# A change to a kernel

A Trainium2 kernel in raw Bass. Each change is traced through the code before it is run; then its result is given, and at the end why.

## The inputs

From the reference program:

~~~python
D_MODEL = 1024
BATCH = 1
SEQ = 512
DEPTH = 2
HEAD_DIM_ATTN = 64
N_HEADS_SB = 8
N_HEADS_DIL = 8
WIDTH_SB = N_HEADS_SB * HEAD_DIM_ATTN
WIDTH_DIL = N_HEADS_DIL * HEAD_DIM_ATTN
ATTN_WIDTH = WIDTH_SB + WIDTH_DIL
DIL_CONFIGS = ((128, 1), (512, 4), (2048, 16))
Q_BLOCK = 128
NUM_BUCKETS = 32
MAX_DISTANCE = 2048
N_HEADS_MLSTM = 8
HEAD_DIM_MLSTM = D_MODEL // N_HEADS_MLSTM
MLSTM_WIDTH = N_HEADS_MLSTM * HEAD_DIM_MLSTM
MLSTM_CHUNK = 128
CONV_WIDTH = 4
FORGET_BIAS_LO = 3.0
FORGET_BIAS_HI = 6.0
D_FF = 2816
N_EVEN = (DEPTH + 1) // 2
N_ODD = DEPTH // 2
EPS = 1e-6
RMS_EPS = 1e-6
LN_EPS = 1e-5
MIX_WIDTH = D_MODEL
POOL_WIDTH = MIX_WIDTH // 2
POOL_WINDOWS = (2, 4, 8, 16)
POOL_GROUPS = len(POOL_WINDOWS)
POOL_GROUP_DIM = POOL_WIDTH // POOL_GROUPS
SSM_WIDTH = MIX_WIDTH - POOL_WIDTH
SSM_GROUP_DIM = 16
SSM_GROUPS = SSM_WIDTH // SSM_GROUP_DIM
SSM_STATE = 64
DT_MIN = 0.001
DT_MAX = 0.1
CONV_CHANNELS = D_MODEL
CONV_KERNEL = 31
N_EVEN_2 = (DEPTH + 1) // 2
def setup_inputs(seed=0):
    out = dict(first_inputs(seed))
    for name, value in second_inputs(seed + 1).items():
        if name != "x":
            out[name + "_2"] = value
    return out
def setup_inputs(seed=0):
    import zlib
    import numpy as np
    out = dict(_drawn_inputs(seed))
    spreads = {}
    factors = {'mlstm_head_g': 21.919,
     'even_norm_2': 3.741,
     'pool_scale_2': 7.115,
     'ssm_log_dt_2': 41.688,
     'ssm_a_re_2': 64.0,
     'ssm_a_im_2': 37.752,
     'ssm_b_re_2': 55.376,
     'ssm_b_im_2': 50.432,
     'ssm_c_re_2': 54.648,
     'ssm_c_im_2': 51.72,
     'odd_norm_2': 4.361,
     'conv_b_2': 22.722,
     'conv_ln_g_2': 18.569,
     'conv_ln_b_2': 51.012}
    for name, (base, spread) in spreads.items():
        noise = np.random.default_rng([zlib.crc32(name.encode()), seed]).standard_normal(out[name].shape)
        drawn = base * np.exp(spread * noise) if base else spread * noise
        out[name] = jnp.asarray(drawn.astype(out[name].dtype))
    for name, factor in factors.items():
        out[name] = (out[name] * factor).astype(out[name].dtype)
    return out
~~~

## The kernel

This version passes the check below. Parts that the changes do not touch are left out, as marked.

~~~python
from contextlib import ExitStack
import numpy as np
import concourse.bass as bass
from concourse import mybir
F32 = mybir.dt.float32
F32R = mybir.dt.float32r
ALU = mybir.AluOpType
ACT = mybir.ActivationFunctionType
AX = mybir.AxisListType
P = 128
T = 512
D = 1024
KD = D // P
FF = 2816
KF = FF // P
DN = (8, 8, 6)
NB_BUCKETS = 32
RING = 4
SLOT = KD * P
HEADS = 8
EPS_RMS = 1e-6
EPS_LN = 1e-5
CONV_K = 31
PAD = CONV_K - 1
POOL_TAPS = 7
MCONV_K = 4
NSTATE_T = 16
TWO_PI = 6.2831845
ROUND = 12582912.0
NEG = -1e30
STRIP_W = 5 * P
OFF = (0, 512, 896, 1152)
PACKED = 1280
SECTIONS = []
for _name, _kinds in (("ffn0", "f"), ("attn", "a"), ("ffn1", "f"), ("ffn2", "f"), ("mlstm", "m"),
                      ("ffn3", "f"), ("even", "e"), ("odd", "o")):
    SECTIONS += {
# ... lines 38 to 43 left out
BLK, TILE = {}, {}
_b = _t = 0
for _name, _n in SECTIONS:
    BLK[_name], TILE[_name] = _b, _t
    _b += _n
    _t += KD if _name.endswith(("dn", "glu")) else _n
NBLK = dict(SECTIONS)
BLOCKS = _b
SPLIT = {}
_c = 0
for _name, _n in (("ffn0", 8), ("attn", 8), ("ffn1", 8), ("ffn2", 8), ("mlstm", 8), ("ffn3", 8), ("even", 8),
                  ("glu", 4), ("even.y", 8), ("odd", 8), ("odd.y", 8), ("final", 8)):
    SPLIT[_name] = _c
    _c += _n
TNO = {}
_c = 0
for _name, _n in SPLIT.items():
    TNO[_name] = _c
    _c += 0 if _name.startswith("ffn") else 4 if _name == "glu" else 8
NORMS = ["ffn0.pre", "ffn0.post", "attn.pre", "attn.post", "ffn1.pre", "ffn1.post", "ffn2.pre", "ffn2.post",
         "mlstm.pre", "mlstm.post", "ffn3.pre", "ffn3.post", "even.pre", "odd.pre", "odd.ln", "final"]
ACC = {n: i for i, n in enumerate(n for n in NORMS if n != "odd.ln")}
ACC_STEPS = KD + 1
PRE = [n for n in NORMS if not n.endswith(("post", "ln"))]
VEC = {}
# ... lines 69 to 74 left out
NVEC = _c
GCOL = {"ffn0.pre": 0, "ffn0.post": 8, "attn.pre": 16, "attn.post": 24, "ffn1.pre": 32, "ffn1.post": 40,
        "ffn2.pre": 48, "ffn2.post": 56, "mlstm.pre": 64, "mlstm.post": 72, "ffn3.pre": 80, "ffn3.post": 88,
        "even.pre": VEC["even_norm"], "odd.pre": VEC["odd_norm"], "final": VEC["final_norm"]}
C_ID, C_TRI, C_ONE, C_INV = 0, P, 2 * P, 3 * P
NCONST = C_INV + 64
def skewed(scratch):
    w = HEADS * STRIP_W
    return bass.AP(tensor=scratch.tensor, offset=scratch.offset + P - 1,
                   ap=[[w - 1, P], [STRIP_W, HEADS], [1, T]])
def build(nc, x_in, weights, vecs, consts, rel_bias, buckets, w_gates, pool_w, bst, cst, scratch, out):
    ctx = ExitStack()
    with ctx:
        def sem(name):
            return ctx.enter_context(nc.semaphore(name))
        def chunks(ap, n=None):
            return ap.rearrange("p (a n) -> p a n", n=n or T)
        def at(buf, i):
            return buf[:, bass.ds(i, 1), :].rearrange("p a n -> p (a n)")
        base = (nc.sbuf_base + 31) // 32 * 32
        X, XH, XL, HF, MIX = 0, 4096, 8192, 12288, 16384
        RAW = MIX + 24576
        WH, WL = RAW + RING * SLOT, RAW + RING * SLOT + 2 * SLOT
        REST = WL + 2 * SLOT
        def place(name, col, cols, dtype=F32):
            return nc.alloc_sbuf_tensor_at(name + "_sb", [P, cols], dtype, offset=base + 4 * col)
# ... lines 101 to 108 left out
        mix = place("mix", MIX, 24576)
        hh = chunks(place("hh", MIX, KF * T, F32R)[:, :])
        hl = chunks(place("hl", MIX + KF * T, KF * T, F32R)[:, :])
        raw = chunks(place("raw", RAW, RING * SLOT)[:, :], SLOT)
        wh = chunks(place("wh", WH, 2 * SLOT, F32R)[:, :], SLOT)
        wl = chunks(place("wl", WL, 2 * SLOT, F32R)[:, :], SLOT)
        wh_f, hh_f = wh.bitcast(F32), hh.bitcast(F32)
        rest = [REST]
        def sb(name, cols):
            rest[0] += cols
            return place(name, rest[0] - cols, cols)
# ... lines 120 to 124 left out
        small = sb("small", 320)
        wg = sb("wg", KD * 2 * HEADS)
        pw = sb("pw", T)
        sg = hf[:, 0:2, :]
# ... lines 129 to 134 left out
        def region(start, n):
            return mix[:, start:start + n]
# ... lines 137 to 139 left out
        vd = chunks(region(10240, 4 * T))
        strip = chunks(region(12288, HEADS * T))
        mqk = chunks(region(0, 16 * T))
        mv = region(8192, 4 * D).rearrange("p (a n) -> p a n", n=D)
# ... lines 144 to 151 left out
        banks = ctx.enter_context(nc.psum_tensor("banks", [P, 8, T], F32))
# ... lines 153 to 173 left out
        prep = sem("prep")
        prep_act = sem("prep_act")
        prep_pe = sem("prep_pe")
        strip_line = sem("strip_line")
# ... lines 178 to 275 left out
        POSTS = ["ffn0", "attn", "ffn1", "ffn2", "mlstm", "ffn3"]
        FREE0 = 4
        def g_of(name, c):
            col = GCOL[name] + c
            return vec[:, col:col + 1]
        def high_part(act, name, s, k=0):
            if isinstance(k, int) and BLK[name] + k + s + 2 >= BLOCKS:
                return
            act.wait_ge(w_loaded[(s + 2) % RING], 16 * (BLK[name] // RING + (s + 2) // RING + 1) + 4 * k)
            act.wait_ge(blocks_done, BLK[name] + s + 1 + k)
            act.activation(wh[:, s % 2, :], raw[:, (s + 2) % RING, :], ACT.Copy).then_inc(w_hi, 1)
        def low_part(pool, name, s, k=0):
            if isinstance(k, int) and BLK[name] + k + s + 2 >= BLOCKS:
                return
            pool.wait_ge(w_hi, BLK[name] + s + 3 + k)
            pool.tensor_tensor(wl[:, s % 2, :], raw[:, (s + 2) % RING, :], wh_f[:, s % 2, :],
                               ALU.subtract).then_inc(w_split, 1)
        def first_parts(eng, low):
            for s in range(2):
                if low:
                    eng.wait_ge(w_hi, s + 1)
                    eng.tensor_tensor(wl[:, s, :], raw[:, s, :], wh_f[:, s, :], ALU.subtract).then_inc(w_split, 1)
                else:
                    eng.wait_ge(w_loaded[s], 16)
                    eng.activation(wh[:, s, :], raw[:, s, :], ACT.Copy).then_inc(w_hi, 1)
        def low_parts(pool, name):
            with pool.Fori(0, NBLK[name] // 4) as i:
                for s in range(4):
                    low_part(pool, name, s, 4 * i)
        def split_high(act, key, n=KD, src=None, order=None):
            for j in range(n):
                c = order[j] if order else j
                act.wait_ge(t_ready, TNO[key] + j + 1)
                act.activation(xh[:, c, :], (hf if src is None else src)[:, c, :], ACT.Copy).then_inc(hi_ready, 1)
        def split_low(pool, key, n=KD, src=None, order=None):
            for j in range(n):
                c = order[j] if order else j
                pool.wait_ge(hi_ready, SPLIT[key] + j + 1)
                pool.tensor_tensor(xl[:, c, :], (hf if src is None else src)[:, c, :], xh_f[:, c, :],
                                   ALU.subtract).then_inc(xn_ready, 1)
        DT, XR, PHI, R_, EM, SER, MASK, E1, SI, S2, CO, NR, NI, KRE, KIM, DEN, TA, TB = range(0, 288, 16)
        NMX, LSUM, RL = 288, 296, 304
        def col(c, n=16):
            return small[:, c:c + n]
        lines = region(0, HEADS * STRIP_W).rearrange("p (h n) -> p h n", n=STRIP_W)
        bk = region(5120, 640)
        rb = region(5760, 8)
        rb8 = region(5768, 1024).rearrange("p (h n) -> p h n", n=P)
        LB = NB_BUCKETS + 1
        def prep_tensor(pe):
            pe.wait_ge(prep, 2)
            for hh in range(HEADS):
                if hh >= 2:
                    pe.wait_ge(prep_act, hh - 1)
                for half in range(2):
                    last = pe.matmul(banks[:, 2 * (hh % 2) + half, 0:320], rb8[0:LB, hh, :],
                                     bk[0:LB, 320 * half:320 * half + 320], start=True, stop=True)
                last.then_inc(prep_pe, 1)
        def prep_scalar(act):
            act.dma_start(bk[0:LB, :], buckets).then_inc(strip_line, 16)
            act.dma_start(rb[0:NB_BUCKETS, :], rel_bias).then_inc(strip_line, 16)
            act.dma_start(wg[:, :], w_gates).then_inc(strip_line, 16)
            act.dma_start(pw[:, :], pool_w).then_inc(strip_line, 16)
            first_parts(act, False)
            act.wait_ge(in_loaded, 48)
            act.activation(std[:, 0:1], vec[:, 0:1], ACT.Copy).then_inc(a_w, 1)
            act.activation(std[:, 1:2], vec[:, 0:1], ACT.Copy).then_inc(a_oev, 1)
            act.activation(std[:, 2:3], vec[:, 0:1], ACT.Copy).then_inc(a_oev2, 1)
            act.activation(std[:, 3:4], vec[:, 0:1], ACT.Copy).then_inc(a_tc, 1)
            act.activation(std[:, 4:5], vec[:, 0:1], ACT.Copy).then_inc(m_ebc, 1)
            act.activation(std[:, 5:6], vec[:, 0:1], ACT.Copy).then_inc(m_sqr, 1)
            act.activation(std[:, 6:7], vec[:, 0:1], ACT.Copy).then_inc(s_buc, 1)
            for hh in range(HEADS):
                act.wait_ge(prep_pe, hh + 1)
                act.activation(lines[:, hh, :].rearrange("p (a n) -> p a n", a=2),
                               banks[:, 2 * (hh % 2):2 * (hh % 2) + 2, 0:320], ACT.Copy).then_inc(prep_act, 1)
            act.wait_ge(prep_act, HEADS)
            act.dma_start(scratch, region(0, HEADS * STRIP_W)).then_inc(strip_out, 16)
            act.activation(col(DT), vec[:, VEC["log_dt"]:VEC["log_dt"] + 16], ACT.Exp).then_inc(prep_exp, 1)
            act.wait_ge(strip_out, 16)
            act.wait_ge(prep_x, 1)
            act.activation(col(E1), col(XR), ACT.Exp).then_inc(prep_exp, 1)
            act.activation(col(SI), col(PHI), ACT.Sin, scale=TWO_PI).then_inc(prep_exp, 1)
            act.activation(col(S2), col(PHI), ACT.Sin, scale=TWO_PI / 2).then_inc(prep_exp, 1)
        def prep_vector(dve):
            chain = [0]
            def link(ins):
                chain[0] += 1
                ins.then_inc(prep, 1)
                dve.wait_ge(prep, chain[0])
            link(dve.memset(rb[NB_BUCKETS:LB, :], 1.0))
            dve.wait_ge(strip_line, 64)
            link(dve.tensor_copy(rb8[0:LB, :, :], rb[0:LB, :].unsqueeze(2).to_broadcast([LB, HEADS, P])))
            dve.memset(eps[:, 0:1], EPS_RMS)
            dve.memset(eps[:, 1:2], EPS_LN)
            dve.memset(negones[:, :], -1.0).then_inc(tiles_freed, FREE0)
            dve.memset(rstd[:, 0:1], 0.0).then_inc(a_sadd, 2)
            dve.memset(rstd[:, 1:2], 0.0).then_inc(m_dm, 1)
            dve.memset(rstd[:, 2:3], 0.0).then_inc(m_p, 1)
            dve.memset(rstd[:, 3:4], 0.0).then_inc(m_dn, 1)
            dve.memset(rstd[:, 4:5], 0.0).then_inc(m_hid, 2)
            dve.memset(rstd[:, 5:6], 0.0).then_inc(s_rot, 2)
            dve.memset(rstd[:, 7:8], 0.0).then_inc(a_t, 2)
            dve.memset(rstd[:, 8:9], 0.0).then_inc(conv_act, 2)
            dve.memset(rstd[:, 11:12], 0.0).then_inc(h_lo, 2)
            dve.memset(rstd[:, 12:13], 0.0).then_inc(tap_sum, 1)
            dve.memset(rstd[:, 9:10], 0.0).then_inc(s_pr, 4)
            dve.memset(rstd[:, 10:11], 0.0).then_inc(s_ym, 2)
            dve.memset(rstd[:, 6:7], 0.0).then_inc(s_ych, 1)
            dve.wait_ge(in_loaded, 48)
            for c in (8, 40, 56, 88):
                dve.tensor_scalar(vec[:, c:c + 8], vec[:, c:c + 8], 0.5, None, ALU.mult).then_inc(halved, 1)
            dve.wait_ge(halved, 4)
            are, aim = (vec[:, VEC[n]:VEC[n] + 16] for n in ("a_re", "a_im"))
            tt = dve.tensor_tensor
            ts = dve.tensor_scalar
            dve.wait_ge(prep_exp, 1)
            link(tt(col(XR), are, col(DT), ALU.mult))
            link(tt(col(TA), aim, col(DT), ALU.mult))
            link(ts(col(TA), col(TA), float(1 / (2 * np.pi)), None, ALU.mult))
            link(ts(col(TB), col(TA), ROUND, ROUND, ALU.add, ALU.subtract))
            tt(col(PHI), col(TA), col(TB), ALU.subtract).then_inc(prep_x, 1)
            dve.wait_ge(prep_x, 1)
            link(ts(col(TA), col(XR), 0.5, -0.5, ALU.min, ALU.max))
            link(dve.memset(col(SER), 1.0))
            for k in range(9, 1, -1):
                link(dve.scalar_tensor_tensor(col(SER), col(SER), 1.0 / k, col(TA), ALU.mult, ALU.mult))
                link(ts(col(SER), col(SER), 1.0, None, ALU.add))
            link(tt(col(SER), col(SER), col(TA), ALU.mult))
            link(tt(col(MASK), col(TA), col(XR), ALU.is_equal))
            link(tt(col(SER), col(SER), col(MASK), ALU.mult))
            link(ts(col(MASK), col(MASK), -1.0, 1.0, ALU.mult, ALU.add))
# ... lines 408 to 429 left out
        def evac(eng, name, n, fn):
            with eng.Fori(0, n // 4) as i:
                for m in range(4):
                    high_part(eng, name, m, 4 * i)
                    fn(i, m).then_inc(tiles_freed, 1)
# ... lines 435 to 442 left out
        def zcols(kb):
            return (banks[:, 0, :], banks[:, 1, 0:384], banks[:, 2, 0:256], banks[:, 2, 256:384])[kb]
        def packed(buf, kb):
            return buf[:, OFF[kb]:OFF[kb] + T - P * kb]
        def two(buf):
            return buf[:, 0:T], buf[:, T:PACKED].rearrange("p (a n) -> p a n", a=2)
        def attention_in_scalar(act):
            for c in range(16):
                high_part(act, "attn.qk", c % 4, c - c % 4)
                act.activation(qkT[:, c, :], lin[c % 4], ACT.Copy,
                               scale=0.125 if c // 4 % 2 == 0 else 1.0).then_inc(tiles_freed, 1)
            for half, dst in enumerate((va, vd)):
                for s in range(4):
                    high_part(act, "attn.v", s, 4 * half)
                for t in range(4):
                    act.activation(dst[:, t, :], lin[t], ACT.Copy).then_inc(tiles_freed, 1)
# ... lines 459 to 476 left out
                    def scores(qb):
                        pe.wait_ge(a_sadd, 4 * u + qb + 1)
                        pe.matmul(banks[:, 3 + qb % 2, 0:P * (qb + 1)], qdp[rows, P * qb:P * (qb + 1)],
                                  kdp[rows, 0:P * (qb + 1)], start=True, stop=True).then_inc(a_s, 1)
                    def turn(qb):
                        pe.wait_ge(a_p, 4 * u + qb + 1)
                        pe.wait_ge(a_tc, 4 * u + qb + 1)
                        for kb in range(qb + 1):
                            last = pe.transpose(banks[:, 5, P * kb:P * (kb + 1)],
                                                ssb[qb % 2][:, P * kb:P * (kb + 1)], ident)
                        last.then_inc(a_t, 1)
# ... lines 488 to 535 left out
                    def exps(qb):
                        act.wait_ge(a_mx, 4 * u + qb + 1)
                        n = P * (qb + 1)
                        act.activation(ssb[qb % 2][:, 0:n], ssb[qb % 2][:, 0:n], ACT.Exp,
                                       bias=small[:, NMX + qb:NMX + qb + 1],
                                       accum_out=small[:, LSUM + qb:LSUM + qb + 1]).then_inc(a_exp, 1)
                    def copy_turned(qb):
                        act.wait_ge(a_t, 4 * u + qb + 3)
                        for kb in range(qb + 1):
                            o = OFF[kb] + P * (qb - kb)
                            last = act.activation(pT[e][:, o:o + P], banks[:, 5, P * kb:P * (kb + 1)], ACT.Copy)
                        last.then_inc(a_tc, 1)
# ... lines 548 to 569 left out
        def attention_vector(dve):
            dve.wait_ge(strip_in, 16)
            dve.wait_ge(tiles_freed, FREE0 + TILE["attn.v"] + 8)
            with dve.Fori(0, 4) as i:
                dve.tensor_copy(qp, at(qkT, i))
                dve.tensor_copy(kp, at(qkT, i + 4))
                dve.tensor_copy(qdp, at(qkT, i + 8))
                dve.tensor_copy(kdp, at(qkT, i + 12)).then_inc(a_staged, 1)
                dve.tensor_copy(vp.rearrange("p (a n) -> p a n", a=4), va[:, :, bass.ds(P * i, P)])
                dve.tensor_copy(vdp.rearrange("p (a n) -> p a n", a=4),
                                vd[:, :, bass.ds(P * i, P)]).then_inc(a_vst, 1)
                for e in range(2):
                    u = 2 * i + e
                    def add_bias(qb):
                        n = P * (qb + 1)
                        dve.wait_ge(a_s, 4 * u + qb + 1)
                        dve.wait_ge(a_t, 4 * u + qb + 1)
                        dve.tensor_tensor(ssb[qb % 2][:, 0:n], banks[:, 3 + qb % 2, 0:n],
                                          strip[:, bass.ds(u, 1), T - n:T].rearrange("p a n -> p (a n)"),
                                          ALU.add).then_inc(a_sadd, 1)
                        dve.wait_ge(a_sadd, 4 * u + qb + 3)
                        dve.tensor_reduce(small[:, NMX + qb:NMX + qb + 1], ssb[qb % 2][:, 0:n], AX.X, ALU.max,
                                          negate=True).then_inc(a_mx, 1)
                    def normalise(qb):
                        n = P * (qb + 1)
                        dve.wait_ge(a_exp, 4 * u + qb + 1)
                        dve.reciprocal(small[:, RL + qb:RL + qb + 1],
                                       small[:, LSUM + qb:LSUM + qb + 1]).then_inc(a_rl, 1)
                        dve.wait_ge(a_rl, 4 * u + qb + 1)
                        dve.tensor_scalar(ssb[qb % 2][:, 0:n], ssb[qb % 2][:, 0:n],
                                          small[:, RL + qb:RL + qb + 1], None, ALU.mult).then_inc(a_p, 1)
                    add_bias(0)
                    dve.wait_ge(a_ln, u + 1)
                    dve.scalar_tensor_tensor(two(sp_[e])[0], Z01, 0.0, two(ab[e])[0], ALU.max, ALU.add)
                    dve.scalar_tensor_tensor(two(sp_[e])[1], Z23, 0.0, two(ab[e])[1], ALU.max,
                                             ALU.add).then_inc(a_spr, 1)
                    add_bias(1)
                    normalise(0)
                    normalise(1)
                    add_bias(2)
                    normalise(2)
                    add_bias(3)
                    normalise(3)
                for o, ev in ((0, a_oev), (1, a_oev2)):
                    dve.wait_ge(a_oh, 2 * i + o + 1)
                    dve.tensor_tensor(at(xl, i + 4 * o), banks[:, 6 + o, :], at(xh_f, i + 4 * o),
                                      ALU.subtract).then_inc(ev, 1)
        c_row, m_row, e_row = (region(16384 + T * j, T)[0:HEADS, :] for j in range(3))
        i_row, f_row, cum, one_row = (region(17920 + T * j, T)[0:HEADS, :] for j in range(4))
        dm = [region(17920 + PACKED * e, PACKED) for e in range(2)]
        pm = dm
# ... lines 621 to 624 left out
        cbuf = [hf[:, j, :] for j in range(2)]
        ms_sel = [hf_f[0:HEADS, P * e:P * (e + 1)] for e in range(2)]
        ccols_f = hf_f[:, 256:288]
        ccols = ccols_f.rearrange("p (s h) -> p s h", h=HEADS)
        ms_c = [hf_f[:, 288 + 4 * e:292 + 4 * e] for e in range(2)]
        ms_g = [hf_f[:, 296 + e:297 + e] for e in range(2)]
        dn = [hf[:, 2 + e, :] for e in range(2)]
        fac = [hf[:, 4 + e, :] for e in range(2)]
        def gates_tensor(pe):
            pe.wait_ge(strip_line, 64)
            for g in range(2):
                for k in range(KD):
                    if g == 0:
                        pe.wait_ge(t_ready, TNO["mlstm"] + k + 1)
                    last = pe.matmul(banks[0:HEADS, 4 + g, :], wg[:, 2 * HEADS * k + HEADS * g:
                                                                 2 * HEADS * k + HEADS * (g + 1)],
                                     hf[:, k, :], start=(k == 0), stop=(k == KD - 1))
            last.then_inc(g_pe, 1)
        def mlstm_tensor(pe):
            pe.wait_ge(g_rows, 1)
            for s in range(4):
                last = pe.transpose(banks[:, 6, HEADS * s:HEADS * (s + 1)], c_row[:, P * s:P * (s + 1)],
                                    ident[0:HEADS, 0:HEADS])
            last.then_inc(g_pe, 1)
            pe.wait_ge(g_cols, 1)
# ... lines 650 to 686 left out
        def mlstm_scalar(act):
# ... lines 688 to 695 left out
            with act.Fori(0, 4) as i:
                for m in range(4):
                    high_part(act, "mlstm.qk", m, 4 * i)
                    act.wait_ge(tiles_freed, FREE0 + TILE["mlstm.qk"] + 4 * i + m + 1)
                    act.activation(at(mqk, 4 * i + m), cbuf[m % 2], ACT.Silu).then_inc(conv_act, 1)
            for half in range(2):
                for s in range(4):
                    high_part(act, "mlstm.v", s, 4 * half)
                for t in range(4):
                    act.activation(mv[:, t, T * half:T * (half + 1)], lin[t], ACT.Copy).then_inc(tiles_freed, 1)
            evac(act, "mlstm.o", 8, lambda i, m: act.activation(at(sigo, 4 * i + m), lin[m], ACT.Sigmoid))
            with act.Fori(0, 4) as i:
                for e in range(2):
# ... lines 709 to 731 left out
        def mlstm_vector(dve):
            tt, ts, stt = dve.tensor_tensor, dve.tensor_scalar, dve.scalar_tensor_tensor
            chain = [0]
            def link(ins):
                chain[0] += 1
                ins.then_inc(g_chain, 1)
                dve.wait_ge(g_chain, chain[0])
            dve.wait_ge(g_pe, 1)
            dve.memset(one_row, 1.0)
            link(ts(i_row, banks[0:HEADS, 4, :], vec[0:HEADS, VEC["b_i"]:VEC["b_i"] + 1], None, ALU.add))
            ts(f_row, banks[0:HEADS, 5, :], vec[0:HEADS, VEC["b_f"]:VEC["b_f"] + 1], None,
               ALU.add).then_inc(g_vec, 1)
# ... lines 744 to 753 left out
            with dve.Fori(0, 4) as i:
                for m in range(4):
# ... lines 756 to 760 left out
                    for tap in (2, 1, 0):
                        d = 3 - tap
                        dve.wait_ge(conv_v, 12 * i + 3 * m + d)
                        last = stt(c[:, d:T], lin[m][:, 0:T - d], w(tap), c[:, d:T], ALU.mult, ALU.add)
                        last.then_inc(conv_v if tap > 0 else tiles_freed, 1)
            dve.wait_ge(g_pe, 2)
            dve.tensor_copy(ccols_f, banks[:, 6, 0:32]).then_inc(g_cols, 1)
# ... lines 768 to 826 left out
        def tables_pool(pool):
            pool.wait_ge(e_bb, 8)
            pool.iota(iota_t, [[1, T]], base=0, channel_multiplier=0,
                      allow_small_or_imprecise_dtypes=True).then_inc(iota_ready, 1)
# ... lines 831 to 844 left out
        def tables_scalar(act, n):
            act.wait_ge(tab, n + 1)
            act.activation(at(sinT, n), at(sinT, n), ACT.Sin, scale=TWO_PI)
            act.activation(at(cosT, n), at(cosT, n), ACT.Sin, scale=TWO_PI).then_inc(tab_act, 1)
# ... lines 849 to 865 left out
        Y_ORDER = (4, 5, 6, 7, 0, 1, 2, 3)
# ... lines 867 to 872 left out
            def drive(c, j):
                n = 4 * c + j
                rows = slice(32 * j, 32 * j + 32)
                if j == 0:
                    pe.wait_ge(s_staged, c + 1)
                pe.wait_ge(s_buc, n + 1)
                for q in range(2):
                    last = pe.matmul(banks[:, 4 + q, :], bts[q][rows, :], ucs[rows, :], start=True, stop=True)
                last.then_inc(s_bu, 1)
# ... lines 882 to 894 left out
            def input_chunk(c, last=False):
                for j in range(3):
                    drive(c, j + 1)
                    read_out(c, j)
                if not last:
                    drive(c + 1, 0)
                read_out(c, 3)
# ... lines 902 to 932 left out
            def take(c, j):
                n = 4 * c + j
                act.wait_ge(s_bu, n + 1)
                act.wait_ge(s_rot, n + 1)
                act.activation(br[j % 2], banks[:, 4, :], ACT.Copy)
                act.activation(bi[j % 2], banks[:, 5, :], ACT.Copy).then_inc(s_buc, 1)
# ... lines 939 to 963 left out
        def residual(dve, name):
            with dve.Fori(0, 2) as i:
                for m in range(4):
                    dve.wait_ge(blocks_done, BLK[name] + 4 * i + m + 1)
                    dve.tensor_tensor(at(x, 4 * i + m), at(x, 4 * i + m), lin[m], ALU.add).then_inc(tiles_freed, 1)
# ... lines 969 to 971 left out
            def v3(ap):
                return ap.rearrange("p (a n) -> p a n", a=NSTATE_T)
            def gain(c):
                return col(c).unsqueeze(2).to_broadcast([P, NSTATE_T, 32])
# ... lines 976 to 986 left out
            def add_skip(c):
                dve.wait_ge(s_ym, 8 * c + 10)
                stt(at(uin, c), at(uin, c), vec[:, bass.ds(c + VEC["ssm_d"], 1)], banks[:, 6, :],
                    ALU.mult, ALU.add).then_inc(s_ych, 1)
# ... lines 991 to 1078 left out
        def odd_tensor(pe):
            for c in range(KD):
                pe.wait_ge(o_conv, c + 1)
                last = pe.matmul(banks[:, 6, :], ones, cc[:, c, :], start=(c == 0), stop=(c == KD - 1))
            last.then_inc(o_sum, 1)
            sumsq_of(pe, squares, 64)
# ... lines 1085 to 1116 left out
        def odd_vector(dve):
# ... lines 1118 to 1121 left out
            with dve.Fori(0, 4) as i:
# ... lines 1123 to 1125 left out
                for tap in range(own):
                    for s in range(2):
                        w = vec[:, bass.ds(2 * CONV_K * i + (cw + CONV_K * s + tap), 1)]
                        if tap == 0:
                            dve.wait_ge(g_mul, 2 * i + s + 1)
                            ts(cs_[s], gs[s][:, 0:T], w, vec[:, bass.ds(2 * i + (VEC["conv_b"] + s), 1)],
                               ALU.mult, ALU.add).then_inc(o_v, 1)
                        else:
                            dve.wait_ge(o_v, 2 * own * i + 2 * (tap - 1) + s + 2)
                            stt(cs_[s], gs[s][:, tap:tap + T], w, cs_[s], ALU.mult, ALU.add).then_inc(o_v, 1)
# ... lines 1136 to 1151 left out
            residual(dve, "odd.out")
        def take_std(act, name):
            n = norm_no[name]
            which = 1 if name == "odd.ln" else 0
            act.wait_ge(sumsq_ready, n + 1)
            act.activation(std[:, :], ps_n, ACT.Sqrt, bias=eps[:, which:which + 1],
                           scale=1.0 / D).then_inc(std_ready, 1)
        def norm_stats(dve, name):
            n = norm_no[name]
            dve.wait_ge(std_ready, n + 1)
            dve.reciprocal(rstd[:, :], std[:, :]).then_inc(rstd_ready, 1)
            dve.wait_ge(rstd_ready, n + 1)
        def acc_start(dve, name):
            dve.memset(acc[:, :], 0.0).then_inc(acc_ready, 1)
        def acc_add(dve, name, chunk, k):
            dve.wait_ge(acc_ready, ACC_STEPS * ACC[name] + 1 + k)
            dve.tensor_tensor(acc[:, :], acc[:, :], chunk, ALU.add).then_inc(acc_ready, 1)
        def sum_acc(pe, name):
            pe.wait_ge(acc_ready, ACC_STEPS * (ACC[name] + 1))
            if norm_no[name] > 0:
                pe.wait_ge(std_ready, norm_no[name])
            pe.matmul(ps_n, ones, acc[:, :], start=True, stop=True).then_inc(sumsq_ready, 1)
        def sumsq_of(pe, signal, base, buf=sq):
            for c in range(KD):
                pe.wait_ge(signal, base + c + 1)
                last = pe.matmul(ps_n, ones, buf[:, c, :], start=(c == 0), stop=(c == KD - 1))
            last.then_inc(sumsq_ready, 1)
        def product3(pe, dst, q, t, in_hi, in_lo, first, last):
            cols = slice(t * P, (t + 1) * P)
            pe.matmul(dst, wh[:, q, cols], in_hi, start=first, stop=False)
            pe.matmul(dst, wl[:, q, cols], in_hi, start=False, stop=False)
            return pe.matmul(dst, wh[:, q, cols], in_lo, start=False, stop=last)
        def block_mm(pe, dst, q, hi, lo, n=KD, k0=0, total=KD):
            for k in range(n):
                last = product3(pe, dst, q, k, hi[:, k0 + k, :], lo[:, k0 + k, :], k0 + k == 0,
                                k0 + k == total - 1)
            last.then_inc(blocks_done, 1)
        block = ctx.enter_context(nc.Block())
        @block.sync
        def _(sp):
            for dst, src in ((cst_sb[:, :], consts), (vec[:, :], vecs), (x, x_in)):
                sp.dma_start(dst, src).then_inc(in_loaded, 16)
            def load(i, s):
                sp.dma_start(raw[:, s, :], weights[bass.ds(4 * i + s, 1)].rearrange("b p n -> (b p) n")
                             ).then_inc(w_loaded[s], 16)
# ... lines 1197 to 1206 left out
        def _(pe):
            def first_pair(name, key, order=range(KD)):
                pe.wait_ge(tiles_freed, FREE0 + TILE[name])
                pe.wait_ge(w_split, BLK[name] + 2)
                for j, k in enumerate(order):
                    pe.wait_ge(xn_ready, SPLIT[key] + j + 1)
                    for s in range(2):
                        last = product3(pe, lin[s], s, k, xh[:, k, :], xl[:, k, :], j == 0, j == KD - 1)
                        if j == KD - 1:
                            last.then_inc(blocks_done, 1)
            def linear(name, key=None, order=range(KD)):
                if key:
                    first_pair(name, key, order)
                    for s in (2, 3):
                        pe.wait_ge(w_split, BLK[name] + s + 1)
                        block_mm(pe, lin[s], s % 2, xh, xl)
                with pe.Fori(1 if key else 0, NBLK[name] // 4) as i:
                    for s in range(4):
                        pe.wait_ge(w_split, BLK[name] + s + 1 + 4 * i)
                        pe.wait_ge(tiles_freed, FREE0 + TILE[name] + 4 * i + s - 3)
                        block_mm(pe, lin[s], s % 2, xh, xl)
            def token_major(name):
                for half in range(2):
                    pe.wait_ge(tiles_freed, FREE0 + TILE[name] + 4 * half)
                    for b in range(4):
                        pe.wait_ge(w_split, BLK[name] + 4 * half + b + 1)
                        for kk in range(2):
                            k = 2 * b + kk
# ... lines 1235 to 1242 left out
            def ffn(name, idx):
                gu, dn_ = name + ".gu", name + ".dn"
                first_pair(gu, name)
                for s in (2, 3):
                    pe.wait_ge(w_split, BLK[gu] + s + 1)
                    block_mm(pe, lin[s], s % 2, xh, xl)
                    if s == 2:
                        sum_acc(pe, name + ".pre")
                with pe.Fori(1, KF // 2) as i:
                    for s in range(4):
                        pe.wait_ge(w_split, BLK[gu] + s + 1 + 4 * i)
                        if s % 2 == 0:
                            pe.wait_ge(tiles_freed, FREE0 + TILE[gu] + 4 * i + s - 2)
                        block_mm(pe, lin[s], s % 2, xh, xl)
                pe.wait_ge(h_lo, 2 + KF * idx + 16)
                with pe.Fori(0, 2) as i:
                    for m in range(4):
                        pe.wait_ge(tiles_freed, FREE0 + TILE[dn_] + 4 * i + m - 3)
                        k0 = 0
                        for j, n in enumerate(DN):
                            pe.wait_ge(w_split, BLK[dn_] + 3 * m + j + 1 + 12 * i)
                            if j == 2 and m == 0:
                                pe.wait_ge(h_lo, 2 + KF * (idx + 1))
                            block_mm(pe, lin[m], (3 * m + j) % 2, hh, hl, n=n, k0=k0, total=KF)
                            k0 += n
                sum_acc(pe, name + ".post")
            pe.wait_ge(in_loaded, 48)
            prep_tensor(pe)
            ffn("ffn0", 0)
            sum_acc(pe, "attn.pre")
            linear("attn.qk", "attn")
# ... lines 1274 to 1300 left out
        def _(act):
            def square_x(u, ffn_name=None):
                for c in range(KD):
                    if u == 0:
                        act.wait_ge(in_loaded, 48)
                    elif u <= 6:
                        act.wait_ge(x_ready, 8 * (u - 1) + c + 1)
                    else:
                        act.wait_ge(tiles_freed, FREE0 + TILE[("even.out", "odd.out")[u - 7]] + c + 1)
                    if ffn_name:
                        act.activation(xh[:, c, :], x[:, c, :], ACT.Copy,
                                       scale=g_of(ffn_name + ".pre", c)).then_inc(hi_ready, 1)
                    act.activation(hf[:, c, :], x[:, c, :], ACT.Square).then_inc(squares, 1)
            def branch_out(name):
                per = NBLK[name] // KD
                dst = sq if per > 1 else mix_sq
                with act.Fori(0, 2) as i:
                    for m in range(4):
                        for j in range(per):
                            high_part(act, name, per * m + j, 4 * per * i)
                        act.activation(at(dst, 4 * i + m), lin[m], ACT.Square).then_inc(branch_sq, 1)
                        act.activation(at(hf, 4 * i + m), lin[m], ACT.Copy).then_inc(tiles_freed, 1)
            def ffn(name, idx):
                gu = name + ".gu"
                def silu(i, s):
                    act.wait_ge(gate_scaled, KF * idx + 2 * i + s + 1)
                    act.activation(sg[:, s, :], sg[:, s, :], ACT.Silu).then_inc(gate_act, 1)
                def hidden_high(i, s):
                    act.wait_ge(tiles_freed, FREE0 + TILE[gu] + 4 * i + 2 * s + 2)
                    act.activation(at(hh, 2 * i + s), ht[:, s, :], ACT.Copy).then_inc(h_hi, 1)
                for s in range(2):
                    high_part(act, gu, s)
                take_std(act, name + ".pre")
                high_part(act, gu, 2)
                silu(0, 0)
                hidden_high(0, 0)
                silu(0, 1)
                high_part(act, gu, 3)
                hidden_high(0, 1)
                with act.Fori(1, KF // 2) as i:
                    for s in range(2):
                        high_part(act, gu, 2 * s, 4 * i)
                        silu(i, s)
                        high_part(act, gu, 2 * s + 1, 4 * i)
                        hidden_high(i, s)
                branch_out(name + ".dn")
                take_std(act, name + ".post")
            prep_scalar(act)
            square_x(0, "ffn0")
            ffn("ffn0", 0)
            square_x(1)
            take_std(act, "attn.pre")
            split_high(act, "attn")
            attention_in_scalar(act)
            attention_scalar(act)
            branch_out("attn.out")
            take_std(act, "attn.post")
            square_x(2, "ffn1")
            ffn("ffn1", 1)
            square_x(3, "ffn2")
            ffn("ffn2", 2)
            square_x(4)
            take_std(act, "mlstm.pre")
            split_high(act, "mlstm")
            mlstm_scalar(act)
            branch_out("mlstm.out")
            take_std(act, "mlstm.post")
            square_x(5, "ffn3")
            ffn("ffn3", 3)
            square_x(6)
            take_std(act, "even.pre")
            split_high(act, "even")
            even_scalar(act)
            square_x(7)
            take_std(act, "odd.pre")
            split_high(act, "odd")
            odd_scalar(act)
            square_x(8)
            take_std(act, "final")
        @block.vector
        def _(dve):
            def add_square(name, c):
                if c == 0:
                    acc_start(dve, name)
                dve.wait_ge(squares, 8 * pre_no[name] + (8 if name == "final" else 0) + c + 1)
                acc_add(dve, name, hf[:, c, :], c)
            def sum_squares(name):
                for c in range(KD):
                    add_square(name, c)
                norm_stats(dve, name)
            def branch_squares(name):
                buf = sq if name.startswith("ffn") else mix_sq
                acc_start(dve, name + ".post")
                base = 8 * POSTS.index(name)
                with dve.Fori(0, 2) as i:
                    for m in range(4):
                        dve.wait_ge(branch_sq, base + 4 * i + m + 1)
                        acc_add(dve, name + ".post", at(buf, 4 * i + m), 4 * i + m)
            def pre(name, summed=False):
                if summed:
                    norm_stats(dve, name)
                else:
                    sum_squares(name)
                for c in range(KD):
                    dve.scalar_tensor_tensor(hf[:, c, :], x[:, c, :], g_of(name, c), rstd[:, :],
                                             ALU.mult, ALU.mult).then_inc(t_ready, 1)
            LAG = 3
            def low_x(dve, name, c):
                dve.wait_ge(hi_ready, SPLIT[name] + c + 1)
                dve.scalar_tensor_tensor(xl[:, c, :], x[:, c, :], g_of(name + ".pre", c), xh_f[:, c, :],
                                         ALU.mult, ALU.subtract).then_inc(xn_ready, 1)
            def post(name, next_ffn=None, next_mixer=None):
                branch_squares(name)
                norm_stats(dve, name + ".post")
                n = 8 * POSTS.index(name)
                for c in range(KD + LAG):
                    if c < KD:
                        dve.scalar_tensor_tensor(hf[:, c, :], hf[:, c, :], g_of(name + ".post", c), rstd[:, :],
                                                 ALU.mult, ALU.mult).then_inc(scaled, 1)
                    if next_ffn and c >= LAG:
                        low_x(dve, next_ffn, c - LAG)
                    if next_mixer and c >= LAG:
                        add_square(next_mixer + ".pre", c - LAG)
            def ffn(name, idx, next_ffn=None, next_mixer=None):
                sum_squares(name + ".pre")
                gu, dn = name + ".gu", name + ".dn"
                with dve.Fori(0, KF // 2) as i:
                    for s in range(2):
                        n = 2 * i + (KF * idx + s)
                        dve.wait_ge(blocks_done, BLK[gu] + 4 * i + 2 * s + 1)
                        dve.wait_ge(tiles_freed, FREE0 + TILE[gu] + 4 * i + 2 * s - 2)
                        dve.tensor_tensor(sg[:, s, :], lin[2 * s], rstd[:, :], ALU.mult).then_inc(gate_scaled, 1)
                        dve.wait_ge(blocks_done, BLK[gu] + 4 * i + 2 * s + 2)
                        dve.wait_ge(h_lo, n + 1)
                        dve.tensor_tensor(ht[:, s, :], lin[2 * s + 1], rstd[:, :], ALU.mult).then_inc(up_scaled, 1)
                        dve.wait_ge(gate_act, n + 1)
                        dve.wait_ge(up_scaled, n + 1)
                        dve.tensor_tensor(ht[:, s, :], ht[:, s, :], sg[:, s, :], ALU.mult).then_inc(tiles_freed, 2)
                post(name, next_ffn, next_mixer)
            prep_vector(dve)
            for c in range(KD):
                low_x(dve, "ffn0", c)
            ffn("ffn0", 0, next_mixer="attn")
            pre("attn.pre", True)
            attention_vector(dve)
            post("attn", "ffn1")
            ffn("ffn1", 1, "ffn2")
            ffn("ffn2", 2, next_mixer="mlstm")
            pre("mlstm.pre", True)
            mlstm_vector(dve)
            post("mlstm", "ffn3")
            ffn("ffn3", 3, next_mixer="even")
            pre("even.pre", True)
            even_vector(dve)
            pre("odd.pre")
            odd_vector(dve)
            pre("final")
        @block.gpsimd
        def _(pool):
            def update(name):
                n = 8 * POSTS.index(name)
                for c in range(KD):
                    pool.wait_ge(scaled, n + c + 1)
                    pool.tensor_tensor(x[:, c, :], x[:, c, :], hf[:, c, :], ALU.add).then_inc(x_ready, 1)
            def ffn(name, idx):
                gu = name + ".gu"
                def hidden_low(i, s):
                    pool.wait_ge(h_hi, KF * idx + 2 * i + s + 1)
                    pool.sem_inc(pool_turn, 1)
                    pool.tensor_tensor(at(hl, 2 * i + s), ht[:, s, :], at(hh_f, 2 * i + s),
                                       ALU.subtract).then_inc(h_lo, 1)
                for s in range(3):
                    low_part(pool, gu, s)
                hidden_low(0, 0)
                low_part(pool, gu, 3)
                hidden_low(0, 1)
                with pool.Fori(1, KF // 2) as i:
                    for s in range(2):
                        low_part(pool, gu, 2 * s, 4 * i)
                        low_part(pool, gu, 2 * s + 1, 4 * i)
                        hidden_low(i, s)
                low_parts(pool, name + ".dn")
                update(name)
            first_parts(pool, True)
            ffn("ffn0", 0)
            pool.wait_ge(blocks_done, BLK["attn.qk"])
            pool.dma_start(strip, skewed(scratch)).then_inc(strip_in, 16)
# ... lines 1488 to 1501 left out
            def gated(i, s):
                pool.wait_ge(tiles_freed, FREE0 + TILE["odd.in"] + 4 * i + 2 * s + 2)
                pool.sem_inc(pool_turn, 1)
                g = gpad[:, bass.ds(2 * i + s, 1), PAD:PAD + T].rearrange("p a n -> p (a n)")
                pool.tensor_tensor(g, g, at(sig_o, 2 * i + s), ALU.mult).then_inc(g_mul, 1)
            with pool.Fori(0, 4) as i:
                for s in range(2):
# ... lines 1509 to 1512 left out
                    for j in range(1, POOL_TAPS):
# ... lines 1514 to 1516 left out
                        pool.sem_inc(pool_turn, 1)
                        pool.tensor_tensor(a, taps[0] if j == 1 else a, taps[j],
                                           ALU.add).then_inc(tap_sum, 2 if j == POOL_TAPS - 1 else 1)
            with pool.Fori(4, 6) as i:
                for s in range(4):
# ... lines 1522 to 1525 left out
def bucket(d):
    if d < 16:
        return d
    return min(16 + int(np.log(d / 16) / np.log(2048 / 16) * 16), NB_BUCKETS - 1)
def bias_columns():
    table = np.zeros((NB_BUCKETS + 1, STRIP_W), np.float32)
    for c in range(STRIP_W):
        d = T - 1 - c
        count = 0 if d < 0 else (d <= 128) + (d % 4 == 0) + (d % 16 == 0)
        if d >= 0:
            table[bucket(d), c] = 1.0
        table[NB_BUCKETS, c] = np.log(count) if count else NEG
    return table
def constants():
    c = np.zeros((P, NCONST), np.float32)
    c[:, C_ID:C_ID + P] = np.eye(P)
    c[:, C_TRI:C_TRI + P] = -np.tril(np.ones((P, P)))
    c[:, C_ONE:C_ONE + P] = 1.0
    for g, w in enumerate((2, 4, 8, 16)):
        c[:, C_INV + 16 * g:C_INV + 16 * (g + 1)] = 1.0 / np.minimum(np.arange(1, 17), w)
    return c
def kernel(**inputs):
# ... lines 1548 to 1550 left out
    def blocks(w):
        k, n = w.shape
        return w.reshape(k // P, P, n // P, P).transpose(2, 1, 0, 3).reshape(n // P, P, k)
    def row_blocks(w):
        return w.reshape(4, 2, P, T).transpose(0, 2, 1, 3).reshape(4, P, 2 * T)
    def pairs(u, v):
        return np.stack([u, v], 1).reshape(-1, *u.shape[1:])
    def ffn(layer, j):
        w8.append(pairs(blocks(a["ffn_w_gate"][layer, j]), blocks(a["ffn_w_up"][layer, j])))
        down = np.zeros((KD, P, len(DN) * SLOT), np.float32)
        down[:, :, 0:FF] = blocks(a["ffn_w_down"][layer, j])
        w8.append(down.reshape(KD, P, len(DN), SLOT).transpose(0, 2, 1, 3).reshape(-1, P, SLOT))
# ... lines 1563 to 1592 left out
    def per_channel(v):
        return v.reshape(-1, P).T
    def per_state(v):
        return np.broadcast_to(v.reshape(32, -1), (32, 64)).reshape(NSTATE_T, P).T
    vecs = np.zeros((P, NVEC), np.float32)
    for name, v in (("norm_g", per_channel(a["norm_g"])), ("even_norm", per_channel(a["even_norm_2"])),
# ... lines 1599 to 1606 left out
        vecs[:, VEC[name]:VEC[name] + v.shape[1]] = v
    vecs[0:HEADS, VEC["b_i"]] = a["mlstm_b_gates"][0, 0:HEADS]
    vecs[0:HEADS, VEC["b_f"]] = a["mlstm_b_gates"][0, HEADS:]
    def diagonal(v):
        out = np.zeros((NSTATE_T, 2, 64, 2, 16), np.float32)
        v = v.reshape(NSTATE_T, 2, 64, 16)
        out[:, 0, :, 0] = v[:, 0]
        out[:, 1, :, 1] = v[:, 1]
        return out.reshape(NSTATE_T, P, 32).transpose(1, 0, 2).reshape(P, 512)
# ... lines 1616 to 1625 left out
    args = [nc.dram_tensor(k, v.shape, F32, kind="ExternalInput").ap() for k, v in arrays.items()]
    scratch = nc.dram_tensor("scratch", (P, HEADS * STRIP_W), F32, kind="Internal").ap()
    out = nc.dram_tensor("out", (P, KD, T), F32, kind="ExternalOutput").ap()
# ... lines 1629 to 1632 left out
~~~

## The check

Each version is built for the chip and then run in the instruction-level simulator with its race detector on. The run must end, and the outputs must be finite and agree with the reference within bounds. A version can fail by a data race, a semaphore race, a deadlock, NaN or inf, wrong values, a read of memory that it has not written, or a refusal by the build. The simulator fills memory that was never written with NaN and refuses most reads of bytes that still belong to an earlier tile.

## Change 1, to the kernel above

~~~diff
--- before.py
+++ after.py
@@ -328,10 +328,10 @@
                 if hh >= 2:
                     pe.wait_ge(prep_act, hh - 1)
                 for half in range(2):
-                    last = pe.matmul(banks[:, 2 * (hh % 2) + half, 0:320], rb8[0:LB, hh, :],
+                    last = pe.matmul(banks[:, 4 + 2 * (hh % 2) + half, 0:320], rb8[0:LB, hh, :],
                                      bk[0:LB, 320 * half:320 * half + 320], start=True, stop=True)
                 last.then_inc(prep_pe, 1)
-        def prep_scalar(act):
+        def prep_scalar(act, split_x):
             act.dma_start(bk[0:LB, :], buckets).then_inc(strip_line, 16)
             act.dma_start(rb[0:NB_BUCKETS, :], rel_bias).then_inc(strip_line, 16)
             act.dma_start(wg[:, :], w_gates).then_inc(strip_line, 16)
@@ -345,10 +345,11 @@
             act.activation(std[:, 4:5], vec[:, 0:1], ACT.Copy).then_inc(m_ebc, 1)
             act.activation(std[:, 5:6], vec[:, 0:1], ACT.Copy).then_inc(m_sqr, 1)
             act.activation(std[:, 6:7], vec[:, 0:1], ACT.Copy).then_inc(s_buc, 1)
+            split_x()
             for hh in range(HEADS):
                 act.wait_ge(prep_pe, hh + 1)
                 act.activation(lines[:, hh, :].rearrange("p (a n) -> p a n", a=2),
-                               banks[:, 2 * (hh % 2):2 * (hh % 2) + 2, 0:320], ACT.Copy).then_inc(prep_act, 1)
+                               banks[:, 4 + 2 * (hh % 2):6 + 2 * (hh % 2), 0:320], ACT.Copy).then_inc(prep_act, 1)
             act.wait_ge(prep_act, HEADS)
             act.dma_start(scratch, region(0, HEADS * STRIP_W)).then_inc(strip_out, 16)
             act.activation(col(DT), vec[:, VEC["log_dt"]:VEC["log_dt"] + 16], ACT.Exp).then_inc(prep_exp, 1)
@@ -357,7 +358,7 @@
             act.activation(col(E1), col(XR), ACT.Exp).then_inc(prep_exp, 1)
             act.activation(col(SI), col(PHI), ACT.Sin, scale=TWO_PI).then_inc(prep_exp, 1)
             act.activation(col(S2), col(PHI), ACT.Sin, scale=TWO_PI / 2).then_inc(prep_exp, 1)
-        def prep_vector(dve):
+        def prep_vector(dve, split_x):
             chain = [0]
             def link(ins):
                 chain[0] += 1
@@ -383,6 +384,7 @@
             dve.memset(rstd[:, 10:11], 0.0).then_inc(s_ym, 2)
             dve.memset(rstd[:, 6:7], 0.0).then_inc(s_ych, 1)
             dve.wait_ge(in_loaded, 48)
+            split_x()
             for c in (8, 40, 56, 88):
                 dve.tensor_scalar(vec[:, c:c + 8], vec[:, c:c + 8], 0.5, None, ALU.mult).then_inc(halved, 1)
             dve.wait_ge(halved, 4)
@@ -1170,6 +1172,8 @@
             pe.wait_ge(acc_ready, ACC_STEPS * (ACC[name] + 1))
             if norm_no[name] > 0:
                 pe.wait_ge(std_ready, norm_no[name])
+            else:
+                pe.wait_ge(prep_act, HEADS)
             pe.matmul(ps_n, ones, acc[:, :], start=True, stop=True).then_inc(sumsq_ready, 1)
         def sumsq_of(pe, signal, base, buf=sq):
             for c in range(KD):
@@ -1345,8 +1349,7 @@
                         hidden_high(i, s)
                 branch_out(name + ".dn")
                 take_std(act, name + ".post")
-            prep_scalar(act)
-            square_x(0, "ffn0")
+            prep_scalar(act, lambda: square_x(0, "ffn0"))
             ffn("ffn0", 0)
             square_x(1)
             take_std(act, "attn.pre")
@@ -1437,9 +1440,10 @@
                         dve.wait_ge(up_scaled, n + 1)
                         dve.tensor_tensor(ht[:, s, :], ht[:, s, :], sg[:, s, :], ALU.mult).then_inc(tiles_freed, 2)
                 post(name, next_ffn, next_mixer)
-            prep_vector(dve)
-            for c in range(KD):
-                low_x(dve, "ffn0", c)
+            def split_x():
+                for c in range(KD):
+                    low_x(dve, "ffn0", c)
+            prep_vector(dve, split_x)
             ffn("ffn0", 0, next_mixer="attn")
             pre("attn.pre", True)
             attention_vector(dve)
~~~

### Trace

1. The diff in order.
 - `prep_tensor`: output banks move from 0..3 to 4..7, 320 columns each.
 - `prep_scalar`: takes a `split_x` argument, calls it before the `lines` loop, and reads banks 4..7.
 - `prep_vector`: takes `split_x`, calls it after `in_loaded` 48 and before the `halved` operations.
 - `sum_acc`: for norm number 0, adds `pe.wait_ge(prep_act, HEADS)`.
 - Act block: `square_x(0, "ffn0")` moves into `prep_scalar` (writes `xh`, `hf`; increments `hi_ready`, `squares`).
 - Vector block: the `low_x` loop moves into `prep_vector` (writes `xl`; increments `xn_ready`).

2. Bank indices. For hh=0 the matmuls write banks 4 and 5 and Act reads `4:6`. For hh=1 they write 6 and 7 and Act reads `6:8`. hh=2 returns to 4 and 5 after `prep_act` 1; hh=7 uses 6 and 7 after `prep_act` 6, which means the hh=5 copy is complete. The tensor has 8 banks, so 7 is the last legal one, and 320 fp32 columns occupy 1280 of 2048 bytes. Each output is one bank, as the Trainium skill's PSUM page demands. Both sides moved by the same 4, and the source still reshapes to two runs of 320 for the 640 columns of a line. This closes.

3. Does an early start of the ffn0 matmuls meet Act's reads of the prep banks? `first_pair("ffn0.gu", "ffn0")` waits for `tiles_freed` 4, `w_split` 2 and `xn_ready` 1..8. In the old order, `low_x` sat behind `prep_exp`, hence behind all eight copies. Now `xn_ready` can reach 8 while Act is still copying hh=6 and hh=7. PE then writes `lin[0]` and `lin[1]`. The definition of `lin` is left out. The `gates_tensor` use of banks 4 and 5, the attention use of banks 3..7 for its own stages, and `zcols` on 0..2 agree with `lin` being four banks 0..3, and moving prep to 4..7 fits this. On that placement the early writes hit banks 0 and 1 while Act reads 4..7, with no shared bank.

4. Which later ffn0 instructions can touch 4..7 before the copies finish? The blocks for s=2 and 3 go to `lin[2]` and `lin[3]`. They wait for `w_split` 3 and 4, produced from `high_part` in Act's `ffn`, which follows the whole of `prep_scalar`. After s=2 comes `sum_acc("ffn0.pre")`, writing `ps_n`, whose bank is not printed. The new branch waits for `prep_act` 8, incremented on completion of the last copy. `prep_act` has only those eight increments, so 8 means every copy. Whichever bank `ps_n` has, its write is ordered after Act's prep reads. This closes.

5. Could the new waits form a cycle? PE needs `prep` 2 before its first matmul. Vector's first two links provide it, needing `strip_line` 64 from four DMAs Act issues at its start. Both links precede `split_x`. Act's `first_parts` waits for `w_loaded`, then `in_loaded` 48; `square_x(0, ...)` waits only for `in_loaded`. It gives `hi_ready` 1..8. Vector's `low_x` c=0 needs `hi_ready` 1, c=7 needs 8; all are produced without any Vector signal beyond the input loads. Act then waits for `prep_pe` 1..8, and PE goes on with `prep_act` 1..6. After the copies, DT's Exp gives `prep_exp` 1, which Vector needs after the halvings. Vector gives `prep_x`, which Act needs last. PE meanwhile waits in `first_pair` or at s=2 for Act's `high_part(0)`. No wait points back, so there is no cycle.

6. Does the gain read by the moved code conflict with the halving? `g_of("ffn0.pre", c)` is `vec` columns 0..7. The halvings rewrite 8..15, 40..47, 56..63 and 88..95. Act's `scale=` operand and Vector's scalar both read 0..7, which nothing rewrites here. The old Act copy also ran unsynchronised with the halving, on the same disjoint columns. Both moved readers have waited for `in_loaded` 48 directly.

7. Are `xh`, `hf` and `xl` in use by prep when they are now written early? Their columns start at 4096, 8192 and 12288 and lie below MIX at 16384. `lines`, `bk`, `rb` and `rb8` are in `region`, inside `mix`; `col` is in `small`, above WL; `std`, `rstd` and `eps` are other buffers by name. The left-out tail of `prep_vector` (lines 408 to 429) cannot be inspected. From the halvings on, its printed part works wholly on `col` and `vec`, and nothing printed gives it `xl`.

8. Are counts still met by the right increments? `hi_ready` receives 8 from `square_x` before any other user (`SPLIT["ffn0"]` is 0), and `xn_ready` 8 from `low_x`. `squares` receives 8 from Act. `sum_squares("ffn0.pre")` on Vector still follows prep, waiting for `squares` 1..8, and `acc_ready` reaches 9 only there. `prep` and `chain[0]` are untouched by `low_x`, so `link` values 3, 4 and so on still match. The start-up increments of `tiles_freed` and the others precede `split_x`, as before.

9. Does the early PE work disturb the weight ring or `mix`? The first two blocks raise `blocks_done` to 2 earlier, after PE has finished reading slots 0 and 1 of `wh` and `wl`. Pool's `first_parts` finished before `w_split` 2, so releasing the raw slots is safe. Act's replacement of `wh` slot 0 waits for `blocks_done` 1. `hh` overlaps `lines`, but `hidden_high` is issued after Act's `wait_ge(strip_out, 16)`, so the DMA out has landed. `rb8` and `bk` were consumed by PE before `prep_pe` 8, which Act has waited for. `sg`, over `hf` chunks 0 and 1, is written after Vector has added all eight squares, with `acc_ready` and `sumsq_ready` in the path to `rstd`.

10. New references and operands. Vector's `split_x` is defined after `low_x` and before the call; the Act lambda names the local `square_x`. The moved operands keep their shapes and engines. The else branch in `sum_acc` adds a wait only for norm number 0. All of these are legal.

11. Weighing. The riskiest new access is PE's early write of the ffn0 product while Act still copies the bias lines. The bank move separates it for `lin`, and `pe.wait_ge(prep_act, HEADS)` closes it for `ps_n`. The remaining uncertainty is the unseen tail of `prep_vector` and the unseen line defining `lin`. No printed line leads to a failure, so the forecast is that the version passes.

Verdict before the run: it passes the check (chance of passing: 90 in 100).

### Result

The version passed the check.

## Why change 1 passed

A near version failed with a data race:

~~~text
PsumBankConflict: PSUM bank conflict (core 0): Activation READ(banks) and the earlier PE WRITE(banks) both use PSUM bank 0, partitions 0-31, and nothing orders them: the earlier instruction is PE instruction #30 and engine Activation is only synchronized with PE instructions through #14.
Prior Instruction I-172 :  PE Matmult out=[dt.float32@banks_set:[[4096, 128], [1, 512]]] in=[dt.float32r@xh_sb_50_set+1024:[[4096, 128], [1, 512]], dt.float32r@wl_sb_59_set+256:[[2048, 128], [1, 128]]] start_tensor_calc=False stop_tensor_calc=False tile_size=(128, 128) tile_position=(0, 0) 
[cut]
~~~

From that version to this one:

~~~diff
--- before.py
+++ after.py
@@ -329,5 +329,5 @@
                     pe.wait_ge(prep_act, hh - 1)
                 for half in range(2):
-                    last = pe.matmul(banks[:, 2 * (hh % 2) + half, 0:320], rb8[0:LB, hh, :],
+                    last = pe.matmul(banks[:, 4 + 2 * (hh % 2) + half, 0:320], rb8[0:LB, hh, :],
                                      bk[0:LB, 320 * half:320 * half + 320], start=True, stop=True)
                 last.then_inc(prep_pe, 1)
@@ -350,5 +350,5 @@
                 act.wait_ge(prep_pe, hh + 1)
                 act.activation(lines[:, hh, :].rearrange("p (a n) -> p a n", a=2),
-                               banks[:, 2 * (hh % 2):2 * (hh % 2) + 2, 0:320], ACT.Copy).then_inc(prep_act, 1)
+                               banks[:, 4 + 2 * (hh % 2):6 + 2 * (hh % 2), 0:320], ACT.Copy).then_inc(prep_act, 1)
             act.wait_ge(prep_act, HEADS)
             act.dma_start(scratch, region(0, HEADS * STRIP_W)).then_inc(strip_out, 16)
@@ -1173,4 +1173,6 @@
             if norm_no[name] > 0:
                 pe.wait_ge(std_ready, norm_no[name])
+            else:
+                pe.wait_ge(prep_act, HEADS)
             pe.matmul(ps_n, ones, acc[:, :], start=True, stop=True).then_inc(sumsq_ready, 1)
         def sumsq_of(pe, signal, base, buf=sq):
~~~

The change lets PE start ffn0 while Act is still copying the bias lines. `split_x()` now precedes the `lines` loop, so `xn_ready` can reach 8 before `prep_act` reaches 8, and `first_pair` then writes `lin[0]` and `lin[1]`. Previously `low_x` waited behind `prep_exp`, which Act raises only after all eight copies.

What keeps this right is the bank shift: `banks[:, 4 + 2 * (hh % 2) + half, 0:320]` on PE and `banks[:, 4 + 2 * (hh % 2):6 + 2 * (hh % 2), 0:320]` on Act.

The near version kept banks 0..3. Prep issues 16 matmuls, so #30 is the fourteenth of ffn0. At six matmuls per k it is k=2, s=0, second product, which matches `xh_sb_50_set+1024` and `wl_sb_59_set+256`. Act synchronized through #14 has seen `prep_pe` 7, so its read is likely the hh=6 copy of banks 0 and 1. PE needs only `prep_act` 6 to issue hh=7, so nothing orders that copy before #30.

The rule comes from the message and the Trainium skill's PSUM page: two engines on one bank and quadrant at once collide, reads against writes included. On a chip that page gives `PSUM_COLLISION` and wrong data; not run there.

The trace in hindsight. The forecast was right. Step 3 decided it, with step 2's bank count: early writes to `lin[0]` and `lin[1]` against Act's prep reads. It rested on an inference, since the definition of `lin` is left out. The near message confirms that `lin[0]` is bank 0.

Step 6 is false where it says "The old Act copy also ran unsynchronised with the halving". The old `square_x(0, "ffn0")` followed Act's `prep_x` wait, and Vector raises `prep_x` only after `dve.wait_ge(halved, 4)`. The change reversed that order, since `low_x` now waits for `hi_ready` 1..8 before the halvings; disjoint columns, 0..7 against the four halved ranges, are safe in either order.

Step 7 names `xh`, `hf` and `xl` beside 4096, 8192 and 12288, but by `X, XH, XL, HF, MIX = 0, 4096, 8192, 12288, 16384` the second start belongs to `xl` and the third to `hf`; all three still lie below MIX. It left the tail of `prep_vector` open; the pass settles that for the simulator.

To carry over. When work is moved ahead of a set-up loop, list the PSUM banks and quadrants that the newly early matmuls write and those the loop's copies still read, and require that they be disjoint or that the matmuls be ordered after the last copy that shares one, for example by a wait on it.
